# A change to a kernel

A Trainium2 kernel in raw Bass. Each change is traced through the code before it is run; then its result is given, and at the end why.

## The inputs

From the reference program:

~~~python
D_MODEL = 1024
BATCH = 1
SEQ = 1024
DEPTH = 1
MEM_LEN = 256
HEAD_DIM = 64
POOL_WINDOWS = (2, 4, 8, 16)
POOL_GROUPS = len(POOL_WINDOWS)
POOL_WIDTH = D_MODEL // 4
POOL_CH = POOL_WIDTH // POOL_GROUPS
SB_WIDTH = D_MODEL // 2
SB_HEADS = SB_WIDTH // HEAD_DIM
MEM_HEADS = 4
MEM_WIDTH = D_MODEL // 4
MEM_HEAD_DIM = MEM_WIDTH // MEM_HEADS
MIX_WIDTH = POOL_WIDTH + SB_WIDTH + MEM_WIDTH
IN_SPLITS = (POOL_WIDTH, POOL_WIDTH, SB_WIDTH, SB_WIDTH, SB_WIDTH, SB_WIDTH, MEM_WIDTH, MEM_WIDTH)
IN_WIDTH = sum(IN_SPLITS)
Q_BLOCK = 128
EPS = 1e-6
DEPTH_2 = 2
N_A = DEPTH_2 // 2
N_B = DEPTH_2 - N_A
CONV_CH = D_MODEL
CONV_W = 3
N_HEADS = D_MODEL // HEAD_DIM
N_KV_HEADS = 4
GROUP = N_HEADS // N_KV_HEADS
WINDOW = 128
BLOCK = 128
ROT_DIM = HEAD_DIM // 4
ROPE_THETA = 500000.0
NEG_INF = -1e30
_drawn_inputs = setup_inputs
def setup_inputs(seed=0):
    out = dict(first_inputs(seed))
    for name, value in second_inputs(seed + 1).items():
        if name != "x":
            out[name + "_2"] = value
    return out
def setup_inputs(seed=0):
    import zlib
    import numpy as np
    out = dict(_drawn_inputs(seed))
    spreads = {}
    factors = {'norm_g': 3.92,
     'mem_norm_g': 8.0,
     'q_norm_g': 8.0,
     'k_norm_g': 8.0,
     'ln_a_2': 2.787,
     'ln_kv_2': 8.0,
     'k_norm_2': 8.0,
     'ln_b_2': 8.0,
     'q_norm_2': 8.0,
     'sinks_2': 64.0}
    for name, (base, spread) in spreads.items():
        noise = np.random.default_rng([zlib.crc32(name.encode()), seed]).standard_normal(out[name].shape)
        drawn = base * np.exp(spread * noise) if base else spread * noise
        out[name] = __import__('jax').numpy.asarray(drawn.astype(out[name].dtype))
    for name, factor in factors.items():
        out[name] = (out[name] * factor).astype(out[name].dtype)
    return out
~~~

## The kernel

This version passes the check below. Parts that the changes do not touch are left out, as marked.

~~~python
import numpy as np
import concourse.bass as bass
from concourse import mybir
from contextlib import ExitStack
F32 = mybir.dt.float32
F32R = mybir.dt.float32r
U32 = mybir.dt.uint32
ACT = mybir.ActivationFunctionType
ALU = mybir.AluOpType
AX = mybir.AxisListType.X
P = 128
D = 1024
KC = D // P
S = 1024
HALF = 512
# ... lines 16 to 20 left out
B_PAIR = 3
B_LAST = 15
B_MEM = 19
B_GATE = 23
# ... lines 25 to 32 stand in the diff
PAIRS = 4
GROUPS = 8
C_ID, C_BLK, C_PERM, C_ONES, C_LATE, C_WIN, C_ZERO, C_NU, C_NO, C_END = (
    0, 128, 256, 384, 512, 640, 896, 1024, 1152, 1280)
V_G1, V_GM, V_GA, V_GKV, V_GB, V_CONV, V_PS, V_QG, V_KG, V_QG2, V_KG2, V_SINK, V_CNT, V_INV, V_EPS, V_END = (
# ... lines 38 to 40 left out
    half, j = (0, 3 - u) if u < 4 else (1, 11 - u)
# ... lines 42 to 60 left out
def acc_count(half, b, late=False):
    return b + 1 - 4 * (half == 1 and late)
def chunk(t, c, cols=slice(None), rows=slice(None)):
    if isinstance(c, int):
        return t[rows, c, cols]
    return t[rows, bass.ds(c, 1), cols].rearrange("p o n -> p (o n)")
class Chain:
    def __init__(self, eng, sem, i, per):
        self.eng, self.sem, self.i, self.per, self.n = eng, sem, i, per, 0
    def link(self, ins):
        self.n += 1
        ins.then_inc(self.sem, 1)
        self.eng.wait_ge(self.sem, self.i * self.per + self.n)
def build(nc, xT, memT, wall, poolw, consts, vecs, rope, out, x2d, kd):
    ctx = ExitStack()
    with ctx:
        ctx.enter_context(nc.sbuf_tensor("arena", [P, 53120], F32))
        def at(name, kb, shape, dt):
            return nc.alloc_sbuf_tensor_at(name, [P] + shape, dt, offset=BASE + int(kb * KB))
        def sem(name):
            return ctx.enter_context(nc.semaphore(name))
        h0h, h0l = at("h0h", 0, [KC, S], F32R), at("h0l", 32, [KC, S], F32R)
        h1h, h1l = at("h1h", 64, [KC, S], F32R), at("h1l", 96, [KC, S], F32R)
        xs = at("xs", 128, [KC, S], F32)
        wraw = at("wraw", 160, [2, KC, P], F32)
        whi, wlo = at("whi", 168, [2, KC, P], F32R), at("wlo", 176, [2, KC, P], F32R)
        rbc = at("rbc", 184, [S], F32)
        cst = at("cst", 188, [C_NU], F32)
        negu, nego = at("negu", 192, [P], F32R), at("nego", 192.5, [P], F32R)
        vec = at("vec", 193, [V_END], F32)
        M2 = 193.5
        xin = at("xin", 64, [KC, S], F32)
        sq0, ss0 = at("sq0", 128, [2, S], F32), at("ss0", 136, [S], F32)
        ybuf = at("ybuf", 64, [KC, S], F32)
# ... lines 95 to 116 left out
        mph, mpl = at("mph", 136, [2, HALF], F32R), at("mpl", 140, [2, HALF], F32R)
        myt = at("myt", 144, [HALF], F32)
        msm = at("msm", 146, [2, 4, 4], F32)
        pw = at("pw", M2 + 12.5, [2, P], F32)
        pp = [at(f"pp{n}", M2 + 4 + 4.25 * n, [16 + S], F32) for n in (0, 1)]
# ... lines 122 to 142 stand in the diff
        s_ps = ps[:, 2:4, :].rearrange("p a (b c) -> p (a b) c", c=2 * P)
        ident, blkones = cst[:, C_ID:C_ID + P], cst[:, C_BLK:C_BLK + P]
        perm, ones = cst[:, C_PERM:C_PERM + P], cst[:, C_ONES:C_ONES + P]
        late = cst.bitcast(U32)[:, C_LATE:C_LATE + P]
        zero = cst[:, C_ZERO:C_ZERO + P]
        win = cst[:, C_WIN:C_WIN + 2 * P]
        sems = {}
        def sig(name):
            if name not in sems:
                sems[name] = ctx.enter_context(nc.semaphore(name))
            return sems[name]
        const_in, x_in = sig("const_in"), [sig(f"x_in{n}") for n in range(4)]
        w_in = [sig("w_in0"), sig("w_in1")]
        w_hi, w_lo = sig("w_hi"), sig("w_lo")
        acc_ready, acc_free = [sig("acc_ready0"), sig("acc_ready1")], [sig("acc_free0"), sig("acc_free1")]
        h_hi, h_lo = sig("h_hi"), sig("h_lo")
# ... lines 159 to 170 left out
        s_ready, s_free, t_masked, max_ready, m_ready, e_ready, den_ready, p_ready = (
            sig("s_ready"), sig("s_free"), sig("t_masked"), sig("max_ready"), sig("m_ready"), sig("e_ready"),
            sig("den_ready"), sig("p_ready"))
        pt_ready, pt_hi, pt_lo, o_ready, o_low, o_sum, o_done = (
            sig("pt_ready"), sig("pt_hi"), sig("pt_lo"), sig("o_ready"), sig("o_low"), sig("o_sum"), sig("o_done"))
        def group_tokens(g):
            if isinstance(g, int):
                return vtok[:, :, g, :]
            return vtok[:, :, bass.ds(g, 1), :].rearrange("p j o d -> p (j o) d")
        def wait(eng, s, v):
            if not isinstance(v, int) or v > 0:
                eng.wait_ge(s, v)
        def apart(eng):
            eng.sem_inc(sig("apart"), 1)
        def block_done(eng, b, late=False, single=False):
            if single:
                wait(eng, acc_ready[0], b + 1)
            else:
                wait(eng, acc_ready[1], acc_count(1, b, late))
        def block_read(eng, b, late=False, single=False):
            wait(eng, acc_free[0], b + 1)
            if not single:
                wait(eng, acc_free[1], acc_count(1, b, late))
        block = ctx.enter_context(nc.Block())
        @block.sync
        def _(sy):
            sy.dma_start(cst[:, :], consts[:, 0:C_NU]).then_inc(const_in, 16)
            sy.dma_start(af[:, 0, 0:2 * P], consts[:, C_NU:C_END]).then_inc(const_in, 16)
            sy.dma_start(vec[:, :], vecs).then_inc(const_in, 16)
            for n in range(4):
                sy.dma_start(xin[:, 2 * n:2 * n + 2, :], xT[:, 2 * n:2 * n + 2, :]).then_inc(x_in[n], 16)
                if n < 2:
                    sy.dma_start(wraw[:, n, :, :].rearrange("p k m -> p (k m)"), wall[n]).then_inc(w_in[n], 16)
            with sy.Fori(1, NBLK // 2) as i:
                for s in range(2):
                    sy.wait_ge(w_lo, 2 * i + s - 1)
                    sy.dma_start(wraw[:, s, :, :].rearrange("p k m -> p (k m)"),
# ... lines 208 to 218 stand in the diff
                sc.wait_ge(w_in[slot], 16 * (rnd + 1))
                block_done(sc, b - 2, late, single)
                sc.activation(whi[:, slot, :, :], wraw[:, slot, :, :], ACT.Copy).then_inc(w_hi, 1)
            def stack_hi(ip, hd):
                own, oth = slice(64 * hd, 64 * hd + 64), slice(64 - 64 * hd, 128 - 64 * hd)
                block_read(sc, raw_block(ip) + 1)
                wait(sc, z_ready, reused(ip, hd))
                sc.activation(qh[hd][own, :], qraw[own, :], ACT.Copy, scale=0.125)
                sc.activation(qh[hd][oth, :], qraw[own, :], ACT.Copy, scale=0.125)
                sc.activation(kst[hd][own, :], kraw[own, :], ACT.Copy).then_inc(qk_hi, 1)
            def values_hi(ip, hd):
                sc.wait_ge(vt_ready, 2 * ip + hd + 1)
                wait(sc, pv_done, reused(ip, hd))
# ... lines 232 to 261 left out
            def softmax_exp(n, sink, t, sm):
                sc.wait_ge(m_ready, n + 1)
                for q in range(4):
                    ins = sc.activation(t[q], t[q], ACT.Exp, bias=sm[:, 0, q:q + 1], accum_out=sm[:, 1, q:q + 1])
                if sink:
                    ins = sc.activation(sm[:, 2, :], sm[:, 2, :], ACT.Exp)
                ins.then_inc(e_ready, 1)
            def probs_hi(n, dst, src):
                sc.wait_ge(pt_ready, n + 1)
                wait(sc, o_ready, n)
                sc.activation(dst, src, ACT.Copy).then_inc(pt_hi, 1)
            def attended_low(n, dst):
                sc.wait_ge(o_ready, n + 1)
                wait(sc, o_done, n)
                sc.activation(dst, ps[64:128, 6, :], ACT.Copy).then_inc(o_low, 1)
# ... lines 277 to 403 left out
            with sc.Fori(0, KC) as c:
# ... lines 405 to 411 left out
                sc.activation(chunk(h0h, c), cy[:, :], ACT.Copy).then_inc(h_hi, 1)
# ... lines 413 to 419 left out
            norm(5, ps[:, 2:4, :].rearrange("p a b -> p (a b)"), rbc[:, :], S, 1.0 / D, r_log, r_ready, 8)
            for k in range(KC):
                sc.activation(h0h[:, k, :], xs[:, k, :], ACT.Copy, scale=vec[:, V_GB + k:V_GB + k + 1]).then_inc(h_hi, 1)
# ... lines 423 to 505 stand in the diff
                    weight_hi(b + 2, b % 2, b // 2 + 1, late=True)
                block_read(sc, b, True)
                sc.dma_start(out[:, c, :], xs[:, c, :]).then_inc(sig("out_done"), 16)
            sc.wait_ge(sig("out_done"), 16 * KC)
        @block.vector
        def _(ve):
            chain = [0]
            def link(ins):
                chain[0] += 1
                ins.then_inc(sig("dve_chain"), 1)
                ve.wait_ge(sig("dve_chain"), chain[0])
            def read_scaled(dst, b, half, r, late=False, single=False):
                width = M if single else HALF
                ve.wait_ge(acc_ready[half], acc_count(half, b, late))
                ve.tensor_tensor(dst, ps[:, half, 0:width], r, ALU.mult).then_inc(acc_free[half], 1)
            def halves(half):
                return slice(HALF * half, HALF * half + HALF)
            def stack_lo(ip, hd):
                own, oth = slice(64 * hd, 64 * hd + 64), slice(64 - 64 * hd, 128 - 64 * hd)
# ... lines 525 to 533 left out
            def softplus_split(i, n):
# ... lines 535 to 538 left out
                ins = ve.scalar_tensor_tensor(e, ps[:, 2 + n % 4, c0:], 0.0, e, ALU.max, ALU.add)
# ... lines 540 to 594 left out
            for k in range(KC):
# ... lines 596 to 601 left out
                else:
                    ve.wait_ge(sq_used, k)
                    ins = ve.tensor_tensor(ss0[:, :], ss0[:, :], sq0[:, k % 2, :], ALU.add)
# ... lines 605 to 697 left out
            for h in range(4):
                own, oth = slice(64 * (h % 2), 64 * (h % 2) + 64), slice(64 - 64 * (h % 2), 128 - 64 * (h % 2))
                for to in (own, oth):
                    ins = ve.tensor_tensor(mkl[to, h, :], km[own, h // 2, :], mkh.bitcast(F32)[own, h, :],
# ... lines 702 to 708 left out
            for c in range(2):
# ... lines 710 to 715 left out
                for p in range(2):
                    own, oth = slice(64 * p, 64 * p + 64), slice(64 - 64 * p, 128 - 64 * p)
                    ins = ve.tensor_tensor(qs[2 * c + p][oth, :], ybuf[own, 2 + c, :],
# ... lines 719 to 747 left out
                    ve.tensor_tensor(sm[:, 1, :], sm[:, 1, :], sm[:, 2, :], ALU.add).then_inc(sig("den_sum"), 1)
# ... lines 749 to 754 left out
            def probs_lo(n, dst, hi, src):
                ve.wait_ge(pt_hi, n + 1)
                ve.tensor_tensor(dst, src, hi, ALU.subtract).then_inc(pt_lo, 1)
# ... lines 758 to 778 left out
            def y_split_lo(c, base):
                ve.wait_ge(h_hi, base + c + 1)
                ve.tensor_tensor(h0l[:, c, :], ybuf[:, c, :], h0h.bitcast(F32)[:, c, :], ALU.subtract).then_inc(h_lo, 1)
# ... lines 782 to 802 left out
            with ve.Fori(0, KC) as c:
# ... lines 804 to 825 left out
                ve.sem_inc(sig("cy_ready"), 1)
                ve.wait_ge(h_hi, 3 * KC + c + 1)
                cc.link(ve.tensor_tensor(chunk(h0l, c), cy[:, :], chunk(h0h.bitcast(F32), c),
                                         ALU.subtract))
                ve.sem_inc(h_lo, 1)
# ... lines 831 to 835 left out
            for k in range(KC):
                ve.wait_ge(h_hi, 5 * KC + k + 1)
                ve.scalar_tensor_tensor(h0l[:, k, :], xs[:, k, :], vec[:, V_GB + k:V_GB + k + 1],
# ... lines 839 to 934 stand in the diff
                                     ALU.add).then_inc(acc_free[half], 1)
        @block.tensor
        def _(pe):
            def project(b, slot, hi, lo, first, last, late=False, single=False, chunks=None):
                width = M if single else HALF
                for step in range(first, last):
                    half, k = divmod(step, KC)
                    if step == 0:
                        pe.wait_ge(w_lo, b + 1)
                    if k == 0:
                        wait(pe, acc_free[half], acc_count(half, b, late) - 1)
                    if chunks is not None and half == 0:
                        pe.wait_ge(chunks[0], chunks[1] + k + 1)
                    cols = slice(width * half, width * half + width)
                    dst = ps[:, half, 0:width]
# ... lines 950 to 1080 left out
            def group_values(n, values, hi, lo, k0):
                pe.wait_ge(pt_lo, n + 1)
                wait(pe, o_done, n)
                for kb in range(k0, 2):
                    pe.matmul(ps[:, 6, :], values(kb), hi[:, kb, :], start=(kb == k0), stop=False)
                    ins = pe.matmul(ps[:, 6, :], values(kb), lo[:, kb, :], start=False, stop=(kb == 1))
                ins.then_inc(o_ready, 1)
# ... lines 1088 to 1120 left out
            pe.wait_ge(h_lo, 3 * KC)
            with pe.Fori(0, KC) as c:
                for m in range(4):
                    project(B_CONV + 4 * c + m, m % 2, h1h, h1l, 0, 16, late=True)
# ... lines 1125 to 1150 stand in the diff
                    for c in range(2):
                        t = P * (2 * q + j)
# ... lines 1153 to 1186 stand in the diff
            out_blocks(B_OUT3, (h_lo, 6 * KC), True)
_NAMES = ["norm_g", "mem_norm_g", "ln_a_2", "ln_kv_2", "ln_b_2"]
def _constants():
    c = np.zeros((P, C_END), np.float32)
# ... lines 1191 to 1208 left out
def _blocks(w):
    w = np.asarray(w).reshape(KC, P, -1, P)
    return w.transpose(2, 1, 0, 3).reshape(-1, P, D)
def _chunks(v):
    return np.asarray(v).reshape(-1, P).T
def kernel(**inputs):
# ... lines 1215 to 1218 left out
    w_in = _blocks(a["w_in"][0])
    order = [4, 8, 12]
    for i, extra in enumerate((0, 1, 20)):
        order += [5 + i, 9 + i, 13 + i, extra]
# ... lines 1223 to 1232 stand in the diff
        vecs[:, 8 * n:8 * n + 8] = _chunks(a[name])
    vecs[:, V_CONV:V_CONV + 24] = a["conv_a_2"][0, :, 0].reshape(3, KC, P).transpose(2, 1, 0).reshape(P, 24)
    vecs[:, V_PS:V_PS + 2] = _chunks(a["pool_scale"][0])
    for col, name in ((V_QG, "q_norm_g"), (V_KG, "k_norm_g"), (V_QG2, "q_norm_2"), (V_KG2, "k_norm_2")):
        vecs[:, col] = np.concatenate([a[name].reshape(64)] * 2)
# ... lines 1238 to 1256 left out
    x2d = nc.dram_tensor("x2_scratch", (P, KC, S), f32, kind="Internal").ap()
    kd = nc.dram_tensor("key_scratch", (2 * P, S), f32, kind="Internal").ap()
# ... lines 1259 to 1261 left out
~~~

## The check

Each version is built for the chip and then run in the instruction-level simulator with its race detector on. The run must end, and the outputs must be finite and agree with the reference within bounds. A version can fail by a data race, a semaphore race, a deadlock, NaN or inf, wrong values, a read of memory that it has not written, or a refusal by the build. The simulator fills memory that was never written with NaN and refuses most reads of bytes that still belong to an earlier tile.

## Change 1, to the kernel above

~~~diff
--- before.py
+++ after.py
@@ -25,8 +25,10 @@
 B_OUT1 = 28
 B_CONV = 36
 B_OUT2 = 68
-B_KV = 76
-B_Q2 = 80
+B_K2 = 76
+B_Q2 = 78
+B_V2 = 80
+B_NEXT = 82
 B_OUT3 = 96
 NBLK = 104
 UNITS = 24
@@ -122,21 +124,20 @@
         sqx, ssx = at("sqx", M2, [S], F32), at("ssx", M2 + 4, [S], F32)
         cv, cy, ctm = at("cv", M2, [S + 2], F32), at("cy", M2 + 4.25, [S], F32), at("ctm", M2 + 8.25, [S], F32)
         k2 = at("k2", M2, [2, S], F32)
-        v2 = at("v2", 128, [2, S], F32)
+        v2 = at("v2", M2, [2, S], F32)
         rtab = at("rtab", 136, [2, S], F32)
         vtok = at("vtok", 144, [8, 4, 64], F32)
         tq = at("tq", 152, [S], F32)
-        kdup = at("kdup", 156, [S], F32)
+        kdup = at("kdup", 100, [S], F32)
         kdh, kdl = at("kdh", 96, [S], F32R), at("kdl", 100, [S], F32R)
         vs2 = at("vs2", 104, [8, P], F32R)
         q2s = [at(f"q2s{h}", 108 + 4 * h, [S], F32R) for h in range(4)]
         qro = at("qro", 128, [2, S], F32)
-        st = at("st", M2, [4, 2 * P], F32)
+        st = [at("st0", M2, [4, 2 * P], F32), at("st1", 156, [4, 2 * P], F32)]
         p2h = at("p2h", M2 + 4, [2, HALF], F32R)
         p2l = at("p2l", M2 + 8, [2, HALF], F32R)
         y2t = at("y2t", 124, [HALF], F32)
-        y2a = at("y2a", 126, [2, P], F32)
-        sm2 = at("sm2", 127, [4, 4], F32)
+        sm2 = at("sm2", 127, [2, 4, 4], F32)
         nsink_p = at("nsinks", M2 + 14, [16], F32)
         ps = ctx.enter_context(nc.psum_tensor("ps", [P, 8, HALF], F32))
         zb = 2
@@ -208,11 +209,33 @@
                                  wall[bass.ds(2 * i + s, 1)].rearrange("o p n -> (o p) n")).then_inc(w_in[s], 16)
         @block.gpsimd
         def _(pool):
-            with pool.Fori(0, NBLK // 2) as i:
+            def weight_lo(s, b):
+                pool.wait_ge(w_hi, b + 1)
+                pool.tensor_tensor(wlo[:, s, :, :], wraw[:, s, :, :], whi.bitcast(F32)[:, s, :, :],
+                                   ALU.subtract).then_inc(w_lo, 1)
+            def keys_lo(g, blocks):
+                pool.wait_ge(sig("q_hi01"), g + 1)
+                pool.wait_ge(w_lo, blocks)
+                for q in range(2):
+                    own, oth = slice(64 * q, 64 * q + 64), slice(64 - 64 * q, 128 - 64 * q)
+                    pool.tensor_tensor(q2s[q][oth, :], qro[own, 0, :], q2s[q].bitcast(F32)[own, :],
+                                       ALU.subtract).then_inc(sig("q_lo01"), 1)
+                    pool.wait_ge(sig("q_lo01"), 2 * g + q + 1)
+                pool.wait_ge(sig("k2_hi"), g + 1)
+                pool.tensor_tensor(kdl[:, :], kdup[:, :], kdh.bitcast(F32)[:, :], ALU.subtract)\
+                    .then_inc(sig("k2_lo"), 1)
+            with pool.Fori(0, B_NEXT // 2) as i:
                 for s in range(2):
-                    pool.wait_ge(w_hi, 2 * i + s + 1)
-                    pool.tensor_tensor(wlo[:, s, :, :], wraw[:, s, :, :], whi.bitcast(F32)[:, s, :, :],
-                                       ALU.subtract).then_inc(w_lo, 1)
+                    weight_lo(s, 2 * i + s)
+            weight_lo(0, B_NEXT)
+            keys_lo(0, B_NEXT + 1)
+            with pool.Fori(0, 3) as g:
+                for j in (1, 2, 3):
+                    weight_lo(j % 2, B_NEXT + 4 * g + j)
+                keys_lo(g + 1, B_NEXT + 4 * g + 4)
+                weight_lo(0, B_NEXT + 4 * g + 4)
+            for b in range(B_NEXT + 13, NBLK):
+                weight_lo(b % 2, b)
         @block.scalar
         def _(sc):
             def weight_hi(b, slot, rnd, late=False, single=False):
@@ -423,83 +446,135 @@
             sc.wait_ge(h_lo, 6 * KC)
             sc.wait_ge(sig("x2_out"), 16 * KC)
             sc.dma_start(rtab[:, :, :], rope).then_inc(sig("rope_in"), 16)
-            for b in range(B_KV, B_KV + 4):
-                weight_hi(b + 2, b % 2, b // 2 + 1, late=True)
-            def head_norm(src, k, zs):
+            def head_square(k, b, src):
+                block_read(sc, b, True)
                 wait(sc, sig("rot_done"), k)
-                wait(sc, sig("z_done"), zs)
                 sc.activation(tq[:, :], src, ACT.Square).then_inc(sig("hn_sq"), 1)
-                for half in range(2):
-                    sc.wait_ge(sig("hn_sum"), 2 * k + half + 1)
-                    cols = slice(HALF * half, HALF * half + HALF)
-                    sc.activation(tq[:, cols], ps[:, 7, :], ACT.Ln, bias=vec[:, V_EPS:V_EPS + 1],
-                                  scale=1.0 / 64).then_inc(sig("hn_log"), 1)
+            def head_log(k, half):
+                sc.wait_ge(sig("hn_sum"), 2 * k + half + 1)
+                cols = slice(HALF * half, HALF * half + HALF)
+                sc.activation(tq[:, cols], ps[:, 7, :], ACT.Ln, bias=vec[:, V_EPS:V_EPS + 1],
+                              scale=1.0 / 64).then_inc(sig("hn_log"), 1)
+            def head_exp(k):
                 sc.wait_ge(sig("hn_log"), 2 * k + 2)
                 sc.activation(tq[:, :], tq[:, :], ACT.Exp, scale=-0.5).then_inc(sig("hn_r"), 1)
-            for c in range(2):
-                block_read(sc, B_KV + c, True)
-                head_norm(k2[:, c, :], c, 0)
-            sc.wait_ge(sig("rot_done"), 2)
-            sc.dma_start(kd.rearrange("(c p) t -> p c t", p=P), k2[:, :, :]).then_inc(sig("k_out"), 16)
+            for k in range(4):
+                b = B_K2 + k
+                weight_hi(b + 2, b % 2, b // 2 + 1, late=True)
+                head_square(k, b, (k2, qro)[k // 2][:, k % 2, :])
+                head_log(k, 0)
+                head_log(k, 1)
+                head_exp(k)
+                if k == 2:
+                    sc.dma_start(kd.rearrange("(c p) t -> p c t", p=P), k2[:, :, :]).then_inc(sig("k_out"), 16)
+            weight_hi(B_V2 + 2, 0, B_V2 // 2 + 1, late=True)
+            def keys_in(g):
+                wait(sc, s_ready, GROUPS * (g + 1))
+                for p in range(2):
+                    sc.dma_start(kdup[64 * p:64 * p + 64, :],
+                                 kd[bass.ds(64 * g, 64), :]).then_inc(sig("k_in"), 16)
+            def queries_hi(g, c):
+                wait(sc, s_ready, GROUPS * (g + 1))
+                sc.wait_ge(sig("rot_done"), 2 * g + c + 3)
+                for p in range(2):
+                    own = slice(64 * p, 64 * p + 64)
+                    ins = sc.activation(q2s[2 * c + p][own, :], qro[own, c, :], ACT.Copy)
+                ins.then_inc(sig(("q_hi01", "q_hi23")[c]), 1)
+            def keys_hi(g):
+                sc.wait_ge(sig("k_in"), 32 * g + 32)
+                sc.activation(kdh[:, :], kdup[:, :], ACT.Copy).then_inc(sig("k2_hi"), 1)
+            def values_hi2(g):
+                wait(sc, o_ready, GROUPS * (g + 1))
+                apart(sc)
+                sc.activation(vs2[:, :, 0:64], group_tokens(g), ACT.Copy).then_inc(sig("vg_hi"), 1)
+            def gates(g):
+                sc.wait_ge(sig("z_raw"), g + 1)
+                sc.activation(qro[:, :, :], qro[:, :, :], ACT.Silu).then_inc(sig("z_act"), 1)
+                sc.preload_act_table_set("natural_log_exp_and_others")
+            def next_weights(g, j):
+                weight_hi(B_NEXT + 4 * g + j, j % 2, B_NEXT // 2 + 2 * g + j // 2, late=True)
+            def sink_exp(G, b):
+                softmax_exp(G, True, [st[b % 2][:, q, (P if b % GROUPS == 0 else 0):] for q in range(4)],
+                            sm2[:, b % 2])
+            def sink_norm(G, b):
+                sc.wait_ge(den_ready, G + 1)
+                for q in range(4):
+                    t = st[b % 2][:, q, (P if b % GROUPS == 0 else 0):]
+                    ins = sc.activation(t, t, ACT.Copy, scale=sm2[:, b % 2, 3, q:q + 1])
+                ins.then_inc(p_ready, 1)
+            def block_hi(G, b):
+                k0 = 1 if b % GROUPS == 0 else 0
+                probs_hi(G, p2h[:, k0:, :], ps[:, 4 + k0:6, :])
+            sc.wait_ge(sig("k_out"), 16)
             for q in range(4):
                 sc.wait_ge(sig("v2_turned"), q + 1)
                 sc.activation(vtok[:, 2 * q:2 * q + 2, :, :].rearrange("p j g d -> p (j g d)"),
                               ps[:, 4 + q % 2, :], ACT.Copy).then_inc(sig("v2_copied"), 1)
-            sc.wait_ge(sig("k_out"), 16)
-            def group_hi(g):
-                sc.wait_ge(sig("kd_used"), g + 1)
-                for p in range(2):
-                    sc.dma_start(kdup[64 * p:64 * p + 64, :],
-                                 kd[bass.ds(64 * g, 64), :]).then_inc(sig("k_in"), 16)
-                wait(sc, s_ready, GROUPS * g + GROUPS)
-                sc.wait_ge(sig("k_in"), 32 * g + 32)
-                sc.activation(kdh[:, :], kdup[:, :], ACT.Copy).then_inc(sig("kg_hi"), 1)
-                for q in range(4):
-                    own = slice(64 * (q % 2), 64 * (q % 2) + 64)
-                    sc.wait_ge(sig("rot_done"), 2 * g + q // 2 + 3)
-                    ins = sc.activation(q2s[q][own, :], qro[own, q // 2, :], ACT.Copy)
-                ins.then_inc(sig("qg_hi"), 1)
-                wait(sc, o_ready, GROUPS * g + GROUPS)
-                apart(sc)
-                sc.activation(vs2[:, :, 0:64], group_tokens(g), ACT.Copy).then_inc(sig("vg_hi"), 1)
-            def q_block(g, b, m):
-                block_read(sc, b, True)
-                head_norm(qro[:, m, :], 2 + 2 * g + m, 2 * g)
-            def z_block(b, k):
-                sc.wait_ge(sig("z_raw"), k + 1)
-                sc.activation(tq[:, :], tq[:, :], ACT.Silu).then_inc(sig("z_act"), 1)
-            def proj_act(g, m):
-                b = B_Q2 + 4 * g + m
-                weight_hi(b + 2, m % 2, B_Q2 // 2 + 2 * g + m // 2 + 1, late=True)
-                if m < 2:
-                    q_block(g, b, m)
-                else:
-                    z_block(b, 2 * g + m - 2)
-                    if m == 3:
-                        sc.preload_act_table_set("natural_log_exp_and_others")
-            for m in range(4):
-                proj_act(0, m)
+                if q == 0:
+                    keys_in(0)
+            sc.wait_ge(sig("v2_copied"), 4)
+            queries_hi(0, 0)
+            queries_hi(0, 1)
+            keys_hi(0)
+            values_hi2(0)
+            sink_exp(GROUPS, 0)
+            sink_norm(GROUPS, 0)
+            sink_exp(GROUPS + 1, 1)
+            block_hi(GROUPS, 0)
+            sink_norm(GROUPS + 1, 1)
+            sink_exp(GROUPS + 2, 2)
             def attend(g, last):
-                group_hi(g)
-                for n in range(-2, GROUPS):
+                for n in range(GROUPS):
                     G = GROUPS * (g + 1) + n
-                    if n + 2 < GROUPS:
-                        k0 = P if n + 2 == 0 else 0
-                        softmax_exp(G + 2, True, [st[:, q, k0:] for q in range(4)], sm2)
-                    if 0 <= n + 1 < GROUPS:
-                        k0 = 1 if n + 1 == 0 else 0
-                        probs_hi(G + 1, p2h[:, k0:, :], ps[:, 4 + k0:6, :])
-                    if n >= 0:
-                        attended_low(G, y2t[0:64, :])
-                    if not last and n in (2, 4, 6, 7):
-                        proj_act(g + 1, (2, 4, 6, 7).index(n))
+                    more = lambda lag: n + lag < GROUPS or not last
+                    k = 4 + 2 * g + (n - 2) // 2
+                    if not last and n in (2, 4):
+                        head_square(k, B_NEXT + 4 * g + n // 2 - 1, qro[:, n // 2 - 1, :])
+                    if more(1):
+                        block_hi(G + 1, n + 1)
+                    attended_low(G, y2t[0:64, :])
+                    if not last:
+                        if n in (2, 4):
+                            head_log(k, 0)
+                        if n == 4:
+                            head_log(k, 1)
+                            head_exp(k)
+                    if n == 7 and not last:
+                        values_hi2(g + 1)
+                    if more(2):
+                        sink_norm(G + 2, n + 2)
+                    if n == 2 and not last:
+                        head_log(k, 1)
+                        head_exp(k)
+                    if n == 5 and not last:
+                        queries_hi(g + 1, 1)
+                        keys_hi(g + 1)
+                    if n == 7 and not last:
+                        gates(g)
+                    if more(3):
+                        sink_exp(G + 3, n + 3)
+                    if not last and n % 2 == 0:
+                        next_weights(g, n // 2 + 1)
+                    if n == 4 and not last:
+                        keys_in(g + 1)
+                        queries_hi(g + 1, 0)
+                    if last and n in (0, 3, 6):
+                        b = B_NEXT + 13 + n // 3
+                        weight_hi(b, b % 2, b // 2, late=True)
+                    if last and n == 5:
+                        gates(g)
+                    if last and n >= 6:
+                        block_done(sc, B_OUT3 - 1, True)
+                        for c in range(3 * n - 18, 3 * n - 15):
+                            sc.activation(h0h[:, c, :], ybuf[:, c, :], ACT.Copy).then_inc(h_hi, 1)
             with sc.Fori(0, 3) as g:
                 attend(g, False)
             attend(3, True)
-            sc.wait_ge(sig("gated"), 4 * GROUPS)
+            for c in range(6, KC):
+                sc.wait_ge(sig("gated"), 3 + c - 5)
+                sc.activation(h0h[:, c, :], ybuf[:, c, :], ACT.Copy).then_inc(h_hi, 1)
             for c in range(KC):
-                sc.activation(h0h[:, c, :], ybuf[:, c, :], ACT.Copy).then_inc(h_hi, 1)
-            sc.dma_start(xs[:, :, :], x2d).then_inc(sig("x2_in"), 16)
+                sc.dma_start(xs[:, c, :], x2d[:, c, :]).then_inc(sig(f"x2_in{c}"), 16)
             for c in range(KC):
                 b = B_OUT3 + c
                 if b + 2 < NBLK:
@@ -839,96 +914,157 @@
                                         h0h.bitcast(F32)[:, k, :], ALU.mult, ALU.subtract).then_inc(h_lo, 1)
             ve.wait_ge(r_ready, 3)
             ve.wait_ge(sig("x2_out"), 16 * KC)
-            for half in range(2):
-                read_scaled(k2[:, 0, halves(half)], B_KV, half, rbc[:, halves(half)], True)
-            for m in range(1, 4):
-                for half in range(2):
-                    read_scaled((k2, v2)[m // 2][:, m % 2, halves(half)], B_KV + m, half, rbc[:, halves(half)], True)
-            def rotate(x, k, gain, rc):
+            def head_gain(x, k, gain, rc):
                 ve.wait_ge(sig("hn_r"), k + 1)
                 rc(ve.scalar_tensor_tensor(x, x, gain, tq[:, :], ALU.mult, ALU.mult))
                 ve.sem_inc(sig("hn_norm"), 1)
-                for half in range(2):
-                    ve.wait_ge(sig("turned"), 2 * k + half + 1)
-                    rc(ve.tensor_tensor(tq[:, halves(half)], ps[:, 7, :], rtab[:, 1, halves(half)], ALU.mult))
-                    ve.sem_inc(sig("turn_used"), 1)
+            def rotate_sin(k, half):
+                ve.wait_ge(sig("turned"), 2 * k + half + 1)
+                ve.tensor_tensor(tq[:, halves(half)], ps[:, 7, :], rtab[:, 1, halves(half)], ALU.mult)\
+                    .then_inc(sig("turn_used"), 1)
+            def rotate_sum(x, k, rc):
                 rc(ve.tensor_tensor(x, x, rtab[:, 0, :], ALU.mult))
+                ve.wait_ge(sig("turn_used"), 2 * k + 2)
                 rc(ve.tensor_tensor(x, x, tq[:, :], ALU.add))
                 ve.sem_inc(sig("rot_done"), 1)
-            ve.wait_ge(sig("rope_in"), 16)
-            for c in range(2):
-                rotate(k2[:, c, :], c, vec[:, V_KG2:V_KG2 + 1], link)
-            def group_lo(g, rc):
-                ve.wait_ge(sig("kg_hi"), g + 1)
-                rc(ve.tensor_tensor(kdl[:, :], kdup[:, :], kdh.bitcast(F32)[:, :], ALU.subtract))
-                ve.sem_inc(sig("kd_used"), 1)
-                ve.wait_ge(sig("qg_hi"), g + 1)
-                for q in range(4):
+            link(ve.tensor_scalar(vec[:, V_QG2:V_QG2 + 1], vec[:, V_QG2:V_QG2 + 1], 0.125, None, ALU.mult))
+            for k in range(4):
+                x = (k2, qro)[k // 2]
+                for half in range(2):
+                    read_scaled(x[:, k % 2, halves(half)], B_K2 + k, half, rbc[:, halves(half)], True)
+                ve.wait_ge(acc_free[1], acc_count(1, B_K2 + k, True))
+                gain = (V_KG2, V_QG2)[k // 2]
+                head_gain(x[:, k % 2, :], k, vec[:, gain:gain + 1], link)
+                if k == 0:
+                    ve.wait_ge(sig("rope_in"), 16)
+                rotate_sin(k, 0)
+                rotate_sin(k, 1)
+                rotate_sum(x[:, k % 2, :], k, link)
+            ve.wait_ge(sig("k_out"), 16)
+            for m in range(2):
+                for half in range(2):
+                    read_scaled(v2[:, m, halves(half)], B_V2 + m, half, rbc[:, halves(half)], True)
+            def queries_lo(g):
+                ve.wait_ge(sig("q_hi23"), g + 1)
+                for q in (2, 3):
                     own, oth = slice(64 * (q % 2), 64 * (q % 2) + 64), slice(64 - 64 * (q % 2), 128 - 64 * (q % 2))
-                    ins = ve.tensor_tensor(q2s[q][oth, :], qro[own, q // 2, :], q2s[q].bitcast(F32)[own, :],
+                    ins = ve.tensor_tensor(q2s[q][oth, :], qro[own, 1, :], q2s[q].bitcast(F32)[own, :],
                                            ALU.subtract)
-                ins.then_inc(sig("qk2_stack"), 1)
+                ins.then_inc(sig("q_lo23"), 1)
+            def values_lo2(g):
                 ve.wait_ge(sig("vg_hi"), g + 1)
                 ve.tensor_tensor(vs2[:, :, 64:128], group_tokens(g),
                                  vs2.bitcast(F32)[:, :, 0:64], ALU.subtract).then_inc(sig("v2_stack"), 1)
-            def proj_dve(g, m, rc):
-                b = B_Q2 + 4 * g + m
-                if m < 2:
-                    wait(ve, sig("qk2_stack"), g)
-                    for half in range(2):
-                        read_scaled(qro[:, m, halves(half)], b, half, rbc[:, halves(half)], True)
-                    ve.wait_ge(acc_free[1], acc_count(1, b, True))
-                    rotate(qro[:, m, :], 2 + 2 * g + m, vec[:, V_QG2:V_QG2 + 1], rc)
-                else:
-                    k = 2 * g + m - 2
-                    for half in range(2):
-                        read_scaled(tq[:, halves(half)], b, half, rbc[:, halves(half)], True)
-                    ve.wait_ge(acc_free[1], acc_count(1, b, True))
-                    ve.sem_inc(sig("z_raw"), 1)
-                    ve.wait_ge(sig("z_act"), k + 1)
-                    rc(ve.tensor_copy(chunk(ybuf, 2 * g + m - 2), tq[:, :]))
-                    ve.sem_inc(sig("z_done"), 1)
-            link(ve.tensor_scalar(vec[:, V_QG2:V_QG2 + 1], vec[:, V_QG2:V_QG2 + 1], 0.125, None, ALU.mult))
-            ve.wait_ge(sig("k_out"), 16)
-            ve.sem_inc(sig("kd_used"), 1)
-            for m in range(4):
-                proj_dve(0, m, link)
+            def sink_max(G, b, g):
+                softmax_max(G, st[b % 2][:, :, (P if b % GROUPS == 0 else 0):], sm2[:, b % 2], win,
+                            nsink_p[:, bass.ds(4 * g, 4)], G - 1)
+            def sink_sum(G, b):
+                sm = sm2[:, b % 2]
+                ve.wait_ge(e_ready, G + 1)
+                ve.tensor_tensor(sm[:, 1, :], sm[:, 1, :], sm[:, 2, :], ALU.add).then_inc(sig("den_sum"), 1)
+                ve.wait_ge(sig("den_sum"), G + 1 - GROUPS)
+                ve.reciprocal(sm[:, 3, :], sm[:, 1, :]).then_inc(den_ready, 1)
+            def block_lo(G, b):
+                k0 = 1 if b % GROUPS == 0 else 0
+                probs_lo(G, p2l[:, k0:, :], p2h.bitcast(F32)[:, k0:, :], ps[:, 4 + k0:6, :])
+            def block_out(G, g, n):
+                ve.wait_ge(o_low, G + 1)
+                for p in range(2):
+                    ins = ve.tensor_tensor(
+                        ybuf[64 * p:64 * p + 64, bass.ds(2 * g, 2), P * n:P * n + P],
+                        ps[0:64, 6, :].rearrange("d (c p t) -> d p c t", c=2, p=2)[:, p],
+                        y2t[0:64, :].rearrange("d (c p t) -> d p c t", c=2, p=2)[:, p], ALU.add)
+                ins.then_inc(o_done, 1)
+            def next_query(g, m, half):
+                read_scaled(qro[:, m, halves(half)], B_NEXT + 4 * g + m, half, rbc[:, halves(half)], True)
+            def gate_in(b, m, half):
+                read_scaled(qro[:, m, halves(half)], b, half, rbc[:, halves(half)], True)
+            queries_lo(0)
+            ve.wait_ge(sig("v2_copied"), 4)
+            sink_max(GROUPS, 0, 0)
+            values_lo2(0)
+            sink_sum(GROUPS, 0)
+            sink_max(GROUPS + 1, 1, 0)
+            block_lo(GROUPS, 0)
+            sink_sum(GROUPS + 1, 1)
+            sink_max(GROUPS + 2, 2, 0)
             def attend(g, last, rc):
-                group_lo(g, rc)
-                for n in range(-2, GROUPS):
+                for n in range(GROUPS):
                     G = GROUPS * (g + 1) + n
-                    if n + 2 < GROUPS:
-                        k0 = P if n + 2 == 0 else 0
-                        softmax_max(G + 2, st[:, :, k0:], sm2, win, nsink_p[:, bass.ds(4 * g, 4)], G + 2)
-                    if 0 <= n + 1 < GROUPS:
-                        k0 = 1 if n + 1 == 0 else 0
-                        probs_lo(G + 1, p2l[:, k0:, :], p2h.bitcast(F32)[:, k0:, :], ps[:, 4 + k0:6, :])
-                    if n >= 0:
-                        ve.wait_ge(o_low, G + 1)
-                        for p in range(2):
-                            ins = ve.tensor_tensor(
-                                y2a[64 * p:64 * p + 64, :, :],
-                                ps[0:64, 6, :].rearrange("d (c p t) -> d p c t", c=2, p=2)[:, p],
-                                y2t[0:64, :].rearrange("d (c p t) -> d p c t", c=2, p=2)[:, p], ALU.add)
-                        ins.then_inc(o_done, 1)
+                    more = lambda lag: n + lag < GROUPS or not last
+                    k = 4 + 2 * g + (n - 2) // 2
+                    if more(2):
+                        sink_sum(G + 2, n + 2)
+                    if more(1):
+                        block_lo(G + 1, n + 1)
+                    if n + 3 < GROUPS:
+                        sink_max(G + 3, n + 3, g)
+                    if not last and n == 1:
+                        wait(ve, sig("gated"), g)
+                        next_query(g, 0, 0)
+                    if not last and n == 3:
+                        rotate_sin(k, 0)
+                        rotate_sin(k, 1)
+                    if not last and n == 5:
+                        rotate_sin(k, 1)
+                    if not last and n in (3, 5):
+                        rotate_sum(qro[:, n // 2 - 1, :], k, rc)
+                    block_out(G, g, n)
+                    if last:
+                        if n in (1, 2, 4, 5):
+                            if n == 1:
+                                wait(ve, sig("gated"), g)
+                            gate_in(B_OUT3 - 2 + n // 3, n // 3, n % 3 - 1)
+                        if n == 5:
+                            ve.wait_ge(acc_free[1], acc_count(1, B_OUT3 - 1, True))
+                            ve.sem_inc(sig("z_raw"), 1)
+                        if n >= 6:
+                            for c in range(3 * n - 18, 3 * n - 15):
+                                y_split_lo(c, 6 * KC)
+                        continue
+                    if n == 1:
+                        next_query(g, 0, 1)
+                    if n in (2, 4):
+                        ve.wait_ge(acc_free[1], acc_count(1, B_NEXT + 4 * g + n // 2 - 1, True))
+                        head_gain(qro[:, n // 2 - 1, :], k, vec[:, V_QG2:V_QG2 + 1], rc)
+                    if n == 3:
+                        next_query(g, 1, 0)
+                        next_query(g, 1, 1)
+                    if n == 4:
+                        rotate_sin(k, 0)
+                    if n == 5:
+                        ve.wait_ge(sig("q_lo01"), 2 * g + 4)
+                        gate_in(B_NEXT + 4 * g + 2, 0, 0)
+                        queries_lo(g + 1)
+                        gate_in(B_NEXT + 4 * g + 2, 0, 1)
+                    if n == 6:
+                        ve.wait_ge(sig("q_lo23"), g + 2)
+                        gate_in(B_NEXT + 4 * g + 3, 1, 0)
+                    if n == 7:
+                        values_lo2(g + 1)
+                        gate_in(B_NEXT + 4 * g + 3, 1, 1)
+                        ve.wait_ge(acc_free[1], acc_count(1, B_NEXT + 4 * g + 3, True))
+                        ve.sem_inc(sig("z_raw"), 1)
+                    if n >= 5:
+                        sink_max(G + 3, n + 3, g + 1)
+                    if n == 7:
                         ve.wait_ge(o_done, G + 1)
-                        dst = ybuf[:, bass.ds(2 * g, 2), P * n:P * n + P]
-                        ve.tensor_tensor(dst, dst, y2a[:, :, :], ALU.mult).then_inc(sig("gated"), 1)
-                        ve.wait_ge(sig("gated"), G + 1 - GROUPS)
-                    if n + 2 < GROUPS:
-                        k0 = P if n + 2 == 0 else 0
-                        softmax_norm(G + 2, st[:, :, k0:], sm2, True)
-                    if not last and n in (2, 4, 6, 7):
-                        proj_dve(g + 1, (2, 4, 6, 7).index(n), rc)
+                        ve.wait_ge(sig("z_act"), g + 1)
+                        y = ybuf[:, bass.ds(2 * g, 2), :]
+                        ve.tensor_tensor(y, y, qro[:, :, :], ALU.mult).then_inc(sig("gated"), 1)
             with ve.Fori(0, 3) as g:
-                gc = Chain(ve, sig("group_chain"), g, 13)
+                gc = Chain(ve, sig("group_chain"), g, 6)
                 attend(g, False, gc.link)
                 assert gc.n == gc.per, gc.n
             attend(3, True, link)
+            ve.wait_ge(o_done, 5 * GROUPS)
+            ve.wait_ge(sig("z_act"), 4)
+            for c in range(2):
+                ve.tensor_tensor(ybuf[:, 6 + c, :], ybuf[:, 6 + c, :], qro[:, c, :], ALU.mult).then_inc(sig("gated"), 1)
+            for c in range(6, KC):
+                y_split_lo(c, 6 * KC)
             for c in range(KC):
-                y_split_lo(c, 6 * KC)
-            ve.wait_ge(sig("x2_in"), 16)
-            for c in range(KC):
+                ve.wait_ge(sig(f"x2_in{c}"), 16)
                 for half in range(2):
                     ve.wait_ge(acc_ready[half], acc_count(half, B_OUT3 + c, True))
                     ve.tensor_tensor(xs[:, c, halves(half)], ps[:, half, :], xs[:, c, halves(half)],
@@ -1125,26 +1261,33 @@
             out_blocks(B_OUT2, (h_lo, 3 * KC), True)
             pe.wait_ge(sq_used, 3 * KC)
             norm_sum(ssx, 2)
-            project(B_KV, 0, h1h, h1l, 0, 16, late=True, chunks=(h_lo, 4 * KC))
-            for m in range(1, 4):
-                project(B_KV + m, m % 2, h1h, h1l, 0, 16, late=True)
-            def head_sums(k):
+            def head_sum(k, half):
                 pe.wait_ge(sig("hn_sq"), k + 1)
-                for half in range(2):
-                    wait(pe, sig("hn_log"), 2 * k + half)
-                    wait(pe, sig("turn_used"), 2 * k)
-                    pe.matmul(ps[:, 7, :], blkones, tq[:, HALF * half:HALF * half + HALF], start=True,
-                              stop=True).then_inc(sig("hn_sum"), 1)
-            def partners(k, x):
+                wait(pe, sig("hn_log"), 2 * k + half)
+                wait(pe, sig("turn_used"), 2 * k)
+                pe.matmul(ps[:, 7, :], blkones, tq[:, HALF * half:HALF * half + HALF], start=True,
+                          stop=True).then_inc(sig("hn_sum"), 1)
+            def partners(k, x, half):
                 pe.wait_ge(sig("hn_norm"), k + 1)
-                for half in range(2):
-                    wait(pe, sig("turn_used"), 2 * k + half)
-                    pe.matmul(ps[:, 7, :], perm, x[:, HALF * half:HALF * half + HALF], start=True,
-                              stop=True).then_inc(sig("turned"), 1)
-            for c in range(2):
-                head_sums(c)
-                partners(c, k2[:, c, :])
-            block_read(pe, B_KV + 3, True)
+                wait(pe, sig("turn_used"), 2 * k + half)
+                pe.matmul(ps[:, 7, :], perm, x[:, HALF * half:HALF * half + HALF], start=True,
+                          stop=True).then_inc(sig("turned"), 1)
+            project(B_K2, 0, h1h, h1l, 0, 16, late=True, chunks=(h_lo, 4 * KC))
+            for k in range(4):
+                b = B_K2 + k + 1
+                hi, lo = ((h1h, h1l), (h0h, h0l), (h0h, h0l), (h1h, h1l))[k]
+                x = (k2, qro)[k // 2][:, k % 2, :]
+                chunks = (h_lo, 5 * KC) if k == 1 else None
+                project(b, b % 2, hi, lo, 0, 6, late=True, chunks=chunks)
+                head_sum(k, 0)
+                project(b, b % 2, hi, lo, 6, 9, late=True, chunks=chunks)
+                head_sum(k, 1)
+                project(b, b % 2, hi, lo, 9, 14, late=True)
+                partners(k, x, 0)
+                project(b, b % 2, hi, lo, 14, 16, late=True)
+                partners(k, x, 1)
+            project(B_V2 + 1, 1, h1h, h1l, 0, 16, late=True)
+            block_read(pe, B_V2 + 1, True)
             for q in range(4):
                 wait(pe, sig("v2_copied"), q - 1)
                 for j in range(2):
@@ -1153,34 +1296,70 @@
                         a = 256 * j + P * c
                         ins = pe.transpose(ps[:, 4 + q % 2, a:a + P], v2[:, c, t:t + P], ident)
                 ins.then_inc(sig("v2_turned"), 1)
-            for m in range(4):
-                project(B_Q2 + m, m % 2, h0h, h0l, 0, 16, late=True, chunks=(h_lo, 5 * KC) if m == 0 else None)
-                if m < 2:
-                    head_sums(2 + m)
-                    partners(2 + m, qro[:, m, :])
-            plan = {0: [(0, 0, 6)], 1: [(0, 6, 12)], 2: [(0, 12, 16), (1, 0, 2)], 3: [(1, 2, 9)],
-                    4: [(1, 9, 16)], 5: [(2, 0, 10)], 6: [(2, 10, 16)], 7: [(3, 0, 16)]}
+            def block_scores(G, b):
+                b = b % GROUPS
+                k0, keys = (P, slice(0, P)) if b == 0 else (0, slice(P * b - P, P * b + P))
+                group_scores(G, lambda q: q2s[q][:, P * b:P * b + P], (kdh[:, keys], kdl[:, keys]), k0)
+            def block_turn(G, b):
+                k0 = 1 if b % GROUPS == 0 else 0
+                group_turn(G, st[b % 2][:, :, P * k0:], k0)
+            def group_split(g):
+                pe.wait_ge(sig("q_lo01"), 2 * g + 2)
+                pe.wait_ge(sig("q_lo23"), g + 1)
+                pe.wait_ge(sig("k2_lo"), g + 1)
+            group_split(0)
+            block_scores(GROUPS, 0)
+            block_scores(GROUPS + 1, 1)
+            block_turn(GROUPS, 0)
+            block_scores(GROUPS + 2, 2)
+            ends = (0, 9, 17, 26, 34, 43, 52, 60, 64)
+            last_ends = (0, 6, 11, 16, 22, 27, 32, 32, 32)
+            def beside(g, a, z, last=False):
+                while a < z:
+                    m, e = a // 16, min(z, 16 * (a // 16 + 1))
+                    project((B_OUT3 - 2 if last else B_NEXT + 4 * g) + m, m % 2, h0h, h0l, a % 16, e - 16 * m, late=True)
+                    a = e
             def attend(g, last):
-                pe.wait_ge(sig("qk2_stack"), g + 1)
-                for n in range(-2, GROUPS):
+                for n in range(GROUPS):
                     G = GROUPS * (g + 1) + n
-                    if n + 2 < GROUPS:
-                        b = n + 2
-                        k0, keys = (P, slice(0, P)) if b == 0 else (0, slice(P * b - P, P * b + P))
-                        group_scores(G + 2, lambda q: q2s[q][:, P * b:P * b + P], (kdh[:, keys], kdl[:, keys]), k0)
-                    if 0 <= n + 1 < GROUPS:
-                        k0 = 1 if n + 1 == 0 else 0
-                        group_turn(G + 1, st[:, :, P * k0:], k0)
-                    if n >= 0:
-                        if n == 0:
-                            pe.wait_ge(sig("v2_stack"), g + 1)
-                        group_values(G, lambda kb: vs2[:, n - 1 + kb, :], p2h, p2l, 1 if n == 0 else 0)
-                    if not last and n >= 0:
-                        for m, a, z in plan[n]:
-                            project(B_Q2 + 4 * (g + 1) + m, m % 2, h0h, h0l, a, z, late=True)
-                            if z == 16 and m < 2:
-                                head_sums(2 + 2 * (g + 1) + m)
-                                partners(2 + 2 * (g + 1) + m, qro[:, m, :])
+                    k = 4 + 2 * g + (n - 2) // 2
+                    x = qro[:, max(n // 2 - 1, 0) % 2, :]
+                    if n + 1 < GROUPS or not last:
+                        block_turn(G + 1, n + 1)
+                    if n == 0:
+                        pe.wait_ge(sig("v2_stack"), g + 1)
+                    group_values(G, lambda kb: vs2[:, n - 1 + kb, :], p2h, p2l, 1 if n == 0 else 0)
+                    if n + 3 < GROUPS:
+                        block_scores(G + 3, n + 3)
+                    if last:
+                        beside(g, last_ends[n], last_ends[n + 1], True)
+                        continue
+                    a, z = ends[n], ends[n + 1]
+                    if n == 2:
+                        head_sum(k, 0)
+                        beside(g, a, a + 4)
+                        head_sum(k, 1)
+                        beside(g, a + 4, z)
+                    elif n == 3:
+                        partners(k, x, 0)
+                        beside(g, a, a + 3)
+                        partners(k, x, 1)
+                        beside(g, a + 3, z)
+                    elif n == 4:
+                        head_sum(k, 0)
+                        beside(g, a, a + 2)
+                        head_sum(k, 1)
+                        beside(g, a + 2, z - 2)
+                        partners(k, x, 0)
+                        beside(g, z - 2, z)
+                    else:
+                        if n == 5:
+                            partners(k, x, 1)
+                        beside(g, a, z)
+                    if n == 5:
+                        group_split(g + 1)
+                    if n >= 5:
+                        block_scores(G + 3, n + 3)
             with pe.Fori(0, 3) as g:
                 attend(g, False)
             attend(3, True)
@@ -1223,10 +1402,12 @@
     order += [21, 16, 17, 18]
     rows = np.concatenate([np.arange(0, 256), np.arange(768, 1024), np.arange(256, 768)])
     conv = _blocks(a["w_in_a_2"][0]).reshape(4, KC, P, D)[[1, 2, 0, 3]].transpose(1, 0, 2, 3).reshape(-1, P, D)
-    qz = _blocks(a["w_in_b_2"][0]).reshape(2, 4, 2, P, D).transpose(1, 0, 2, 3, 4).reshape(-1, P, D)
+    qz = _blocks(a["w_in_b_2"][0])
+    kv = _blocks(a["w_kv_2"])
+    beside = [n + m for g in range(3) for n in (2 * g + 2, 8 + 2 * g) for m in range(2)] + [14, 15]
     wall = np.concatenate([w_in[order], _blocks(a["w_mem_kv"][0]), w_in[[19, 2, 3, 22, 23]],
-                           _blocks(a["w_out"][0][rows]), conv, _blocks(a["w_out_a_2"][0]), _blocks(a["w_kv_2"]),
-                           qz, _blocks(a["w_out_b_2"][0])])
+                           _blocks(a["w_out"][0][rows]), conv, _blocks(a["w_out_a_2"][0]), kv[:2], qz[:2],
+                           kv[2:], qz[beside], _blocks(a["w_out_b_2"][0])])
     assert wall.shape == (NBLK, P, D)
     vecs = np.zeros((P, V_END), np.float32)
     for n, name in enumerate(_NAMES):
~~~

### Trace

1. The diff in order.
 - Block indices: K2=76, Q2=78, V2=80, NEXT=82.
 - Buffers: `v2` to M2, `kdup` to 100 (on `kdl`), `st` doubled (M2 and 156), `sm2` doubled, `y2a` gone.
 - Pool: weight loop cut at block 82, `keys_lo` added.
 - ACT: K and Q norms, `sink_exp`, `sink_norm`, `gates`, next weights, per-chunk `x2_in`.
 - DVE: sums, maxima, rotations, gate reads, chain of 6.
 - PE: split projections, head sums and partners in bank 7, scores in 2-3, turns in 4-5, values in 6.
 - Host: order of `wall`.

2. Block order. PE uses 76,77 (h1), 78,79 (h0), 80,81 (h1), then 82+4g+m and 94,95. The host gives kv[:2], qz[:2], kv[2:], then for g=0: 2,3,8,9; g=1: 4,5,10,11; g=2: 6,7,12,13; then 14,15. That is 4+16 blocks, each with the right normed input, and the total is unchanged.

3. Weight counts. ACT makes 78..81 in the k loop, 82 with rnd 41, 83+4g..86+4g at n=0,2,4,6, which reaches 94 at g=2, then 95,96,97 at last n=0,3,6 and b+2 from 98. Pool makes 0..81, 82, three plus one per trip up to 94, then 95..103. The wait `w_lo, blocks` is 83 at first and 86+4g inside, equal to the blocks already made. All agree.

4. Overlays. `v2` covers `k2` and is written after `k_out`≥16; the DMA is issued after `head_square(2)` waited `rot_done`≥2. `st0` over `v2`: DVE waits `v2_copied`≥4. `kdup`, `kdh`, `vs2` and `q2s` lie on h1l, last read by block 81. `keys_in(0)` follows `v2_turned`≥1, which PE issues after `block_read(pe, B_V2 + 1, True)`. `st1`, `qro` and `tq` lie on `xs`, covered by the waits on `x2_out` and `h_lo`. `sm2` is 128 bytes at 127 KB, clear of `y2t` at 124..126.

5. Does `kdl` on `kdup` lose the keys? Pool computes kdup−kdh elementwise onto itself after `k2_hi`, so ACT has copied already. The next `keys_in` waits `s_ready` for 8(g+2), so every score reading `kdl` is over. `k_in` is waited at 32g+32, the full sum of both DMAs.

6. Is Pool's `keys_lo` legal? Operands are SBUF only, the two inputs share a start partition, and output moves from one 64-half to the other. The Trainium skill's GPSIMD page says successive Pool instructions do not hold the cores together; a wait on `q_lo01` stands after each subtract, and the two write different q2s tiles. The skill does not forbid the shifted output, and nothing printed shows a refusal.

7. Prologue K/Q, k=0: PE runs block 77 steps 0..5, then `head_sum(0,0)` waits `hn_sq` 1. ACT gives it after `block_read` of 76. Step 8 needs `acc_free[1]` for 76, which DVE posts before `head_gain`. `partners(0,0)` waits `hn_norm` 1; partner half 1 waits `turn_used` 1 from `rotate_sin(0,0)`. At k=3 block 80 is finished before partner 1, so ACT's weight 82 with `block_done` 80 moves.

8. Attention prologue: PE scores 8, 9, turn 8, scores 10. DVE max 8, sum 8, max 9, low 8, sum 9, max 10. ACT exp 8, norm 8, exp 9, hi 8, norm 9, exp 10. Turn 8 needs norm 8, which needs sum 8; low 8 needs hi 8, which needs turn 8 and max 9, both earlier. No cycle.

9. Is `G - 1` the right reuse bound? The argument was G+2 for block G+2 with one buffer. With two, block G reuses G−2, so G−1 turns must be complete. At n=0 max 11 needs turn 9, issued first by PE. `softmax_max` is left out; its old call fits this reading. `sm2` has the same parity, and `sink_norm` reads it before that turn.

10. Middle trip, n=1..3. n=1: steps 9..16 of 64; step 16 needs the read of block 82 half 0, which DVE does before `block_out`, and weight 83, from ACT n=0. n=2: head sums interleave with logs; ACT's norm between the logs needs only DVE's sum at the start of n=2. n=3: step 32 needs `acc_free[0]` for block 83, read by DVE after `block_out(3)`; both partners are issued before step 32, so DVE gets there.

11. n=4,5. `head_square` of k=5+2g needs rotation 4+2g, done by DVE at n=3. At n=5 PE step 48 needs DVE's gate read, itself behind `q_lo01` 2g+4. Pool has made block 85 by then, and ACT's `queries_hi(g+1,0)` at the end of n=4 needs only `rot_done` 2g+5 and the scores of n=4. `group_split` then needs `q_lo23` and `k2_lo`, both reached without the new score. The wait on `q_lo01` also keeps the gate from overwriting `qro` under Pool.

12. n=6,7. Gate block 85 is read at `qro[:,1]` after `q_lo23`. At n=7 `values_hi2` precedes `values_lo2`, and `z_raw` comes before max 10, while ACT's `gates` precedes exp 10. The product waits `z_act` g+1 and `o_done` G+1, and the next trip waits `gated` g before rewriting `qro`. Chain: two gains plus two sums of two, 6.

13. Last group. Steps 0..31 reach blocks 94 and 95. DVE reads (94,0), (94,1), (95,0), (95,1) at n=1,2,4,5, each after the needed step. Weight 96 at n=3 needs block 94, finished at n=2; weight 97 needs 95, finished at n=5. ACT rewrites h0h at n=6 after `block_done` of 95. Chunks 0..5 are ordered because DVE waited `gated` 3 before posting `z_raw` 4, which ACT's gates awaited.

14. Tail. `o_done` 40 and `z_act` 4 precede the last products; ACT waits `gated` 4 and 5, then loads `xs` chunks, whose overlays (`qro`, `st1`) are finished by then. `x2_in{c}` has one DMA each.

15. Banks. Bank 7 alternates through `hn_log`, `turn_used` and `turned`; bank 6 has PE behind `o_done` and DVE behind ACT's `o_low`. The PSUM page's warning about two engines on one bank is answered there. `den_ready` counts rest on left-out `softmax_norm`; the new wait G+1 fits one increment per group.

16. Forecast: no fault is found on any traced place. The riskiest access is the DVE gate write into `qro[:,0]` while Pool splits the next queries, closed by `ve.wait_ge(sig("q_lo01"), 2 * g + 4)`. Remaining doubt lies in the hidden softmax helpers and the shifted Pool output. A pass is expected.

Verdict before the run: it passes the check (chance of passing: 79 in 100).

### Result

The version passed the check.

## Why change 1 passed

A near version failed with a data race:

~~~text
RaceCondition: Single-core race (core 0)
READ(vtok_120) without proper synchronization with prior op WRITE(vtok_120) which is Activation instruction #737, but this READ is only synchronized with Activation instructions through #736.
Prior Instruction I-1626 : ACT Activation wait:S[v2_turned]>=3 out=[dt.float32@vtok_120_set+1024:[[2048, 128], [1, 512]]] in=[dt.float32@ps_set+2048:[[4096, 128], [1, 512]], 0, 1, 0] func=ActivationFunctionType.Copy  update:S[v2_copied]++1
[cut]
~~~

From that version to this one (the hunks that bear on the fault; 5 others are left out):

~~~diff
--- before.py
+++ after.py
@@ -512,4 +513,5 @@
                 if q == 0:
                     keys_in(0)
+            sc.wait_ge(sig("v2_copied"), 4)
             queries_hi(0, 0)
             queries_hi(0, 1)
~~~

The place most easily broken is ACT reading back its own copies. Four copies fill `vtok`, and `values_hi2(0)` then reads group 0's part of each of them on the same engine. In the near version nothing between them proved the last two copies finished. PE's `wait(pe, sig("v2_copied"), q - 1)` reaches only 2 at q=3, so `v2_turned`≥4 vouches for copies q=0 and q=1. The waits on `rot_done`, on `k_in`, and on `s_ready` and `o_ready` for 8, a count the first layer's groups had already reached, add nothing about the last two copies.

The message fits. The write waits `v2_turned`>=3, so it is q=2 at offset +1024, ACT #737, while the read is covered only through #736. The reader is cut off; it is likely `values_hi2(0)`, since DVE waits for 4 itself. `sc.wait_ge(sig("v2_copied"), 4)` closes it.

In the earlier passing kernel, four Q/Z projections stood in between, and `head_norm` waited there on `hn_log`, an increment ACT makes after the copies; the change moved the Q norms ahead of the copies and the Z gates into the attention loop.

The rule comes from the message. The VectorE page agrees: it reports a stale same-engine ScalarE read on trn2 without a semaphore, for an accumulator output used as scale. This pair is not run on a chip.

The trace in hindsight. The forecast was right. The block order, weight counts, overlays and lockstep in steps 2 to 14 recount correctly: w_lo waits 83 and 86+4g, six chained links, 32 steps for blocks 94 and 95, `o_done` 40. The deciding line was never tested, however: step 4 cites `v2_copied`≥4 only for DVE and `st0`, and ACT's own read of `vtok` has no step. Steps 9 and 15 rest on left-out softmax helpers, and step 6 on no printed refusal; the pass settles all three for the simulator and build only. Whether Pool's added waits were needed is not run separately.

To carry over. When a change moves work out from between an engine's write and its own later read, list the waits that went with it and check that one still covers the last write, not only the earlier ones.
